# A change to a kernel

A Trainium2 kernel in raw Bass. Each change is traced through the code before it is run; then its result is given, and at the end why.

## The inputs

From the reference program:

~~~python
D_MODEL = 1024
BATCH = 1
SEQ = 1024
DEPTH = 2
GRID_W = 64
CTX_LEN = 256
HEAD_DIM = 64
Q_BLOCK = 128
WINDOW = 128
ROPE_THETA = 10000.0
RMS_EPS = 1e-6
GN_EPS = 64e-5
N_EVEN = (DEPTH + 1) // 2
N_ODD = DEPTH // 2
A_HEADS = D_MODEL // (2 * HEAD_DIM)
A_KV_HEADS = A_HEADS // 4
B_HEADS = D_MODEL // (2 * HEAD_DIM)
B_LORA = 64
A_WIDTH = A_HEADS * HEAD_DIM
A_KV_WIDTH = A_KV_HEADS * HEAD_DIM
B_WIDTH = B_HEADS * HEAD_DIM
B_PROJ = 3 * B_WIDTH + 4 * B_LORA
EVEN_IN = A_WIDTH + 2 * A_KV_WIDTH + B_PROJ + A_WIDTH + B_WIDTH
EVEN_MIX = A_WIDTH + B_WIDTH
C_HEADS = D_MODEL // HEAD_DIM
C_KV_HEADS = C_HEADS // 4
C_WIDTH = C_HEADS * HEAD_DIM
C_KV_WIDTH = C_KV_HEADS * HEAD_DIM
ODD_IN = C_WIDTH + 2 * C_KV_WIDTH + C_WIDTH
kernel_name = 'hybrid_dit_gqa_rwkv7_swa_prefix'
_drawn_inputs = setup_inputs
def setup_inputs(seed: int = 0) -> dict:
    key = jax.random.key(seed)
    ks = jax.random.split(key, 27)
    f32 = jnp.float32
    D = D_MODEL
    def nrm(k, shape, s):
        return jax.random.normal(k, shape, f32) * s
    return {
        'x': nrm(ks[0], (BATCH, SEQ, D), 1.0),
        'c': nrm(ks[1], (BATCH, D), 1.0),
        'ctx': nrm(ks[2], (BATCH, CTX_LEN, D), 1.0),
        'c_ctx': nrm(ks[3], (D,), 1.0),
        'w_mod': nrm(ks[4], (DEPTH, D, 3 * D), 0.5 * D ** -0.5),
        'b_mod': nrm(ks[5], (DEPTH, 3 * D), 0.01),
        'g_pre': 1.0 + nrm(ks[6], (DEPTH, D), 0.05),
        'g_post': 1.0 + nrm(ks[7], (DEPTH, D), 0.05),
        'w_in_even': nrm(ks[8], (N_EVEN, D, EVEN_IN), D ** -0.5),
        'w_out_even': nrm(ks[9], (N_EVEN, EVEN_MIX, D), EVEN_MIX ** -0.5),
        'qn_a': 1.0 + nrm(ks[10], (N_EVEN, HEAD_DIM), 0.05),
        'kn_a': 1.0 + nrm(ks[11], (N_EVEN, HEAD_DIM), 0.05),
        'mu_b': jax.random.uniform(ks[12], (N_EVEN, B_PROJ), f32, 0.1, 0.9),
        'w0_b': nrm(ks[13], (N_EVEN, 2, B_WIDTH), 0.5),
        'w2_b': nrm(ks[14], (N_EVEN, 2, B_LORA, B_WIDTH), B_LORA ** -0.5),
        'a0_b': nrm(ks[15], (N_EVEN, 2, B_WIDTH), 0.5),
        'a2_b': nrm(ks[16], (N_EVEN, 2, B_LORA, B_WIDTH), B_LORA ** -0.5),
        'kk_b': 0.85 + nrm(ks[17], (N_EVEN, B_WIDTH), 0.05),
        'ka_b': 1.0 + nrm(ks[18], (N_EVEN, B_WIDTH), 0.05),
        'rk_b': nrm(ks[19], (N_EVEN, B_HEADS, HEAD_DIM), 0.1),
        'gn_w_b': 1.0 + nrm(ks[20], (N_EVEN, B_WIDTH), 0.05),
        'gn_b_b': nrm(ks[21], (N_EVEN, B_WIDTH), 0.01),
        'w_in_odd': nrm(ks[22], (N_ODD, D, ODD_IN), D ** -0.5),
        'w_out_odd': nrm(ks[23], (N_ODD, C_WIDTH, D), C_WIDTH ** -0.5),
        'qn_c': 1.0 + nrm(ks[24], (N_ODD, HEAD_DIM), 0.05),
        'kn_c': 1.0 + nrm(ks[25], (N_ODD, HEAD_DIM), 0.05),
        'sink_c': nrm(ks[26], (N_ODD, C_HEADS), 0.5),
    }
def setup_inputs(seed=0):
    import zlib
    import numpy as np
    out = dict(_drawn_inputs(seed))
    spreads = {}
    factors = {'g_post': 2.842,
     'qn_a': 8.0,
     'kn_a': 8.0,
     'kk_b': 6.764,
     'ka_b': 2.721,
     'gn_w_b': 4.337,
     'gn_b_b': 8.0,
     'qn_c': 8.0,
     'kn_c': 8.0,
     'sink_c': 8.0}
    for name, (base, spread) in spreads.items():
        noise = np.random.default_rng([zlib.crc32(name.encode()), seed]).standard_normal(out[name].shape)
        drawn = base * np.exp(spread * noise) if base else spread * noise
        out[name] = __import__('jax').numpy.asarray(drawn.astype(out[name].dtype))
    for name, factor in factors.items():
        out[name] = (out[name] * factor).astype(out[name].dtype)
    return out
~~~

## The kernel

This version passes the check below. Parts that the changes do not touch are left out, as marked.

~~~python
from contextlib import ExitStack
import numpy as np
import concourse.bass as bass
from concourse import mybir
F32 = mybir.dt.float32
F32R = mybir.dt.float32r
ALU = mybir.AluOpType
ACT = mybir.ActivationFunctionType
AX = mybir.AxisListType.X
AXS = mybir.AxisListType.XY
P = 128
D = 1024
SEQ = 1024
CTX = 256
TOK = SEQ + CTX
NT = TOK // P
NTX = SEQ // P
NTC = CTX // P
KC = D // P
HD = 64
# ... lines 21 to 26 left out
BW = 512
PAIRS = BW // P
CHUNK = 64
NCH = TOK // CHUNK
BPROJ = 1792
NFC = BPROJ // P
# ... lines 33 to 35 left out
DECAY = float(np.exp(-0.5))
NEG = -1e30
BLK = 256
C_ID = 0
C_ONES = C_ID + P
# ... lines 41 to 70 left out
    even = np.arange(0, P, 2)
# ... lines 72 to 83 left out
class Stage:
    def __init__(self, nc, name):
        self.nc, self.name, self.stack, self.signals = nc, name, ExitStack(), []
    def sb(self, name, shape, dt=F32):
        return self.stack.enter_context(self.nc.sbuf_tensor(f"{self.name}_{name}", shape, dt))
    def ps(self, name, shape):
        return self.stack.enter_context(self.nc.psum_tensor(f"{self.name}_{name}", shape, F32))
    def sem(self, name):
        self.signals.append(self.nc.alloc_semaphore(f"{self.name}_{name}"))
        return self.signals[-1]
    def sems(self, *names):
        return [self.sem(n) for n in names]
# ... lines 96 to 110 left out
def two_slots(eng, n, body):
    def pair(i):
        for s in range(2):
            body(i, s, i * 2 + s)
    if n >= 2:
        loop(eng, n // 2, pair)
    if n % 2:
        body(n // 2, 0, n - 1)
def at(i):
    return bass.ds(i, 1)
def modulation(nc, c, c_ctx, w_mod, b_mod, mod):
    NB = 3 * D // 512
    with Stage(nc, "modulation") as st:
# ... lines 124 to 127 left out
        bias = st.sb("bias", [2, 2, 3 * D])
        res = st.sb("res", [2, 2, 3 * D])
        acc = [st.ps(f"acc{s}", [P, 512]) for s in range(2)]
        loaded, sig, silu, stored = st.sems("loaded", "sig", "silu", "stored")
        w_in, summed, added = (st.sems(f"{n}0", f"{n}1") for n in ("w_in", "summed", "added"))
# ... lines 133 to 135 left out
        with nc.Block() as block:
            @block.sync
            def _(sp):
# ... lines 139 to 144 left out
                def load(i, s, b, l):
                    sp.wait_ge(summed[s], i)
                    sp.dma_start(w[:, s], w_mod[l].rearrange("(k p) n -> p k n", p=P)[:, :, bass.ds(b * 512, 512)]
                                 ).then_inc(w_in[s], 16)
# ... lines 149 to 159 left out
            def _(dve):
# ... lines 161 to 163 left out
                def add(i, s, b, l):
                    dve.wait_ge(summed[s], i + 1)
                    cols = bass.ds(b * 512, 512)
# ... lines 167 to 183 left out
def projected(nc, name, l, src_x, src_ctx, g_pre, mod, w, jobs, gains, consts, mu=None):
# ... lines 185 to 187 left out
    NX, NA, NG = 3, 3, 3
# ... lines 189 to 212 left out
    with Stage(nc, name) as st:
# ... lines 214 to 218 left out
        ident = st.sb("ident", [P, P])
# ... lines 220 to 229 left out
        sq = area[:, NX * D:]
# ... lines 231 to 244 left out
        ms, sw, vt = aux[:, 0], aux[:, 1], aux[:, 2]
# ... lines 246 to 254 left out
        out_stored = st.sems(*(f"out_stored{s}" for s in range(NG)))
        if mu is not None:
# ... lines 257 to 261 left out
            half = st.sb("half", [P, NFC])
            mu_in, mu_done, neared, kept, mixed = st.sems("mu_in", "mu_done", "neared", "kept", "mixed")
# ... lines 264 to 285 left out
        with nc.Block() as block:
            @block.sync
            def _(sp):
                def load_x(t):
                    if t >= NX:
                        sp.wait_ge(scaled, t - NX + 1)
                    src = src_x[t * P:(t + 1) * P] if t < NTX else src_ctx[(t - NTX) * P:(t - NTX + 1) * P]
# ... lines 293 to 325 left out
            def _(act):
                act.wait_ge(readied, 2 if mu is not None else 1)
                def first(t):
# ... lines 329 to 340 left out
                def read(u):
                    _, n = seg(u)
                    src = acc[u % NA][:, 0:n]
# ... lines 344 to 354 left out
                    to = xs[:, xs_rank[u] % 2, 0:n]
# ... lines 356 to 400 left out
            def _(pool):
# ... lines 402 to 405 left out
                def add(t):
# ... lines 407 to 414 left out
                def store_mix(j):
                    m, b = mix_rank[j], jobs[j]["b"]
                    pool.wait_ge(mixed, m + 1)
                    dst = jobs[j]["dst"][b]
# ... lines 419 to 427 left out
                    pool.tensor_tensor(ht[:, k % 2, 0:n], xs[:, xs_rank[u] % 2, 0:n], table[:, job_of(u)["which"], t0:t0 + n],
                                       ALU.mult).then_inc(cosined, 1)
# ... lines 430 to 435 left out
                def store_heads(u):
# ... lines 437 to 439 left out
                    for dst, part, rows_ in job_of(u)["to"](t0, n):
                        src = (hs, ls)[part][rows_, k % 2, 0:n].bitcast(F32)
                        if len(dst.shape) == 3:
                            src = src.rearrange("p (t n) -> p t n", n=P)
# ... lines 444 to 485 left out
            def _(dve):
# ... lines 487 to 490 left out
                def first(t):
# ... lines 492 to 501 left out
                def keep_low(t):
                    part = (slice(None), slice(None), slice(t * P, (t + 1) * P))
                    dve.wait_ge(high, t + 1)
                    dve.tensor_tensor(lo[part], tr[t % 2], hi[part].bitcast(F32), ALU.subtract).then_inc(low, 1)
                def split(j):
                    s = j % 2
                    dve.wait_ge(w_in[s], (j // 2 + 1) * 16)
                    if j >= 2:
                        dve.wait_ge(summed, last_of[j - 2] + 1)
                    dve.tensor_copy(whi[:, s], raw[:, s]).then_inc(w_high, 1)
                    dve.wait_ge(w_high, j + 1)
                    dve.tensor_tensor(wlo[:, s], raw[:, s], whi[:, s].bitcast(F32), ALU.subtract).then_inc(w_low, 1)
                def gate(u):
                    _, n = seg(u)
                    s = out_rank[u] % NG
                    dve.wait_ge(sig, gate_rank[u] + 1)
                    if out_rank[u] >= NG:
                        dve.wait_ge(out_stored[s], out_rank[u] // NG * 16)
                    dve.tensor_tensor(outs[:, s, 0:n], acc[u % NA][:, 0:n], xs[:, xs_rank[u] % 2, 0:n], ALU.mult).then_inc(gated, 1)
                def mix_job(j):
# ... lines 522 to 528 left out
                    dve.scalar_tensor_tensor(mix[:, m % 2], near[:], half[:, b:b + 1], mix[:, m % 2], ALU.mult, ALU.add).then_inc(mixed, 1)
                def refine(u):
# ... lines 531 to 537 left out
                    dve.scalar_tensor_tensor(hz[:, 0, 0:n], ms[:, 0:n], HD * EPS, hz[:, 0, 0:n], ALU.add, ALU.mult).then_inc(halved, 1)
                    dve.wait_ge(halved, k + 1)
                    dve.scalar_tensor_tensor(hr[:, 0, 0:n], hz[:, 0, 0:n], -1.5, hr[:, 0, 0:n], ALU.add, ALU.mult).then_inc(refined, 1)
                def head_low(u):
# ... lines 542 to 546 left out
                    dve.tensor_tensor(ls[:, k % 2, 0:n], ho[:, 0:n], hs[:, k % 2, 0:n].bitcast(F32), ALU.subtract).then_inc(split_lo, 1)
                def norm(u):
# ... lines 549 to 551 left out
                    dve.wait_ge(refined, k + 1)
# ... lines 553 to 563 left out
                first(0)
                split(0)
                first(1)
                split(1)
                if mu is not None:
                    dve.wait_ge(mu_in, 16)
                    dve.tensor_scalar(keep[:], mus[:], -1.0, 1.0, ALU.mult, ALU.add).then_inc(mu_done, 1)
                    dve.tensor_scalar(half[:], mus[:], 0.5, None, ALU.mult).then_inc(mu_done, 1)
                for what, i in order:
                    if what == "T":
                        if i + 2 < NT:
                            first(i + 2)
# ... lines 576 to 591 left out
                    if is_kind(i - 2, "rope"):
                        norm(i - 2)
            @block.tensor
            def _(pe):
                pe.wait_ge(loaded, 128)
                def turn(t):
                    pe.wait_ge(shifted, t + 1)
                    if t >= 2:
                        pe.wait_ge(low, t - 1)
                    for k in range(KC):
                        last = pe.transpose(tr[t % 2][:, k, :], xn[:, t % NX, k * P:(k + 1) * P], ident[:])
                    last.then_inc(turned, 1)
                def product(u):
# ... lines 605 to 607 left out
                    pe.wait_ge(low, min(NT, (t0 + n) // P))
# ... lines 609 to 614 left out
                    split_products(pe, acc[u % NA][:, 0:n], lambda k: whi[:, j % 2, k, :], lambda k: wlo[:, j % 2, k, :],
                                   lambda k: hi[:, k, t0:t0 + n], lambda k: lo[:, k, t0:t0 + n]).then_inc(summed, 1)
                def measure(u):
# ... lines 618 to 621 left out
                    if k >= 1:
                        pe.wait_ge(halved, k)
                    pe.matmul(ms[:, 0:n], block1[:], hsq[:, k % 2, 0:n], start=True, stop=True)
                    pe.matmul(sw[:, 0:n], rot[:, job_of(u)["which"]], xs[:, xs_rank[u] % 2, 0:n], start=True, stop=True).then_inc(measured, 1)
                def turn_back(u):
# ... lines 627 to 629 left out
                    if k >= 1:
                        pe.wait_ge(v_moved, k)
                    for c in range(n // P):
                        last = pe.transpose(vt[:, c * P:(c + 1) * P], xs[:, xs_rank[u] % 2, c * P:(c + 1) * P], ident[:])
                    last.then_inc(v_turned, 1)
                for what, i in order:
                    if what == "T":
                        turn(i)
                        continue
                    if i < NU:
                        product(i)
                    if is_kind(i - 1, "rope"):
                        measure(i - 1)
                    if is_kind(i - 1, "value"):
                        turn_back(i - 1)
def decayed_streams(nc, rkvz, w0, w2, a0, a2, k_k, k_a, r_k, consts, streams, wcs, vtok, bonus):
    SPANS = ((0, 512), (512, 512), (1024, 256))
    with Stage(nc, "decay") as st:
        ones = st.sb("ones", [P, P])
        ident = st.sb("ident", [P, P])
        carry = st.sb("carry", [P, 2, TOK])
        tz = st.sb("tz", [P, TOK])
# ... lines 652 to 849 stand in the diff
    ORDER = ([NTX, NTX + 1] + list(range(NTX)), [NTX + 1, NTX] + list(range(NTX))[::-1])
    with Stage(nc, "scan") as st:
        ident = st.sb("ident", [P, P])
        eye = st.sb("eye", [P, HD])
        gmask = st.sb("gmask", [P, 2, 2, CHUNK])
        lmask = st.sb("lmask", [P, LEVELS + 1, CHUNK])
        state = st.sb("state", [P, 2, 2, 4, HD])
        wend = st.sb("wend", [P, 2, 2, 2, 2, NT])
        L = [st.sb(f"L{s}", [P, 2, 2, 4 * P]) for s in range(2)]
        V = [st.sb(f"V{s}", [P, 2, 2 * P]) for s in range(6)]
        RI = [st.sb(f"RI{s}", [P, NU, P]) for s in range(2)]
        LA = [st.sb(f"LA{s}", [P, NU, 2, HD]) for s in range(2)]
        LB = st.sb("LB", [P, NU, HD])
        DG = st.sb("DG", [P, NU, HD])
        AV = [st.sb(f"AV{s}", [P, NU, P]) for s in range(3)]
        off = [st.sb(f"off{s}", [P, LEVELS, NU, HD]) for s in range(2)]
        X = [st.sb(f"X{s}", [P, NU, HD]) for s in range(2)]
        XT = [st.sb(f"XT{s}", [P, NU, HD]) for s in range(3)]
        Y = [st.sb(f"Y{s}", [P, NU, HD]) for s in range(2)]
        PD = [st.sb(f"PD{s}", [P, NU, P]) for s in range(2)]
        YO = [st.sb(f"YO{s}", [P, 2, 4, HD]) for s in range(2)]
        EQ = [st.sb(f"EQ{s}", [P, NU, P]) for s in range(2)]
        U = [st.sb(f"U{s}", [P, NU, 2, P]) for s in range(4)]
# ... lines 873 to 875 left out
        sums = [st.ps(f"sums{d}", [P, 2, 4, HD]) for d in range(2)]
        ident_in, masks_in, zero_in, wend_in, eyes_in = st.sems("ident_in", "masks_in", "zero_in", "wend_in", "eyes_in")
        (turned, turn_read, gram_in, gram_read, shifted, diagonal, started, off_done, av_in, av_read, x0_in, x0_read,
         p_in, p_read, eq_in, eq_read, z_in, state_new, out_read) = st.sems(
            "turned", "turn_read", "gram_in", "gram_read", "shifted", "diagonal", "started", "off_done", "av_in", "av_read",
            "x0_in", "x0_read", "p_in", "p_read", "eq_in", "eq_read", "z_in", "state_new", "out_read")
        l_in, r_in, stored, y_in, y_read, xy_in, x_less, yx_in, xt_less = (st.sems(f"{n}0", f"{n}1") for n in (
            "l_in", "r_in", "stored", "y_in", "y_read", "xy_in", "x_less", "yx_in", "xt_less"))
        v_in = st.sems(*(f"v_in{s}" for s in range(6)))
        def half_of(c):
            return slice(c * HD, (c + 1) * HD)
        def unit(h, d, g):
# ... lines 888 to 899 left out
        with nc.Block() as block:
            @block.sync
            def _(sp):
                def load_streams(j):
                    s, r = j % 2, j % 2
                    for d in range(2):
                        for g in range(2):
                            sp.dma_start(L[s][:, d, g], streams[d, 2 * r + g, :, tile(j, d)]).then_inc(l_in[s], 16)
                def load_values(j):
                    s, r = j % 6, j % 2
                    for d in range(2):
                        sp.dma_start(V[s][:, d], vtok[tile(j, d) * P:(tile(j, d) + 1) * P, 2 * r * P:2 * (r + 1) * P]
                                     ).then_inc(v_in[s], 16)
                def load_reads(j):
                    s, r = j % 2, j % 2
                    for d in range(2):
                        for g in range(2):
                            for c in range(2):
                                sp.dma_start(
                                    RI[s][half_of(c), unit(0, d, g):NU:4, half_of(c)],
                                    streams[d, 2 * r + g, :, tile(j, d), c * CHUNK:(c + 1) * CHUNK].rearrange(
# ... lines 921 to 927 left out
                sp.dma_start(ident[:], consts[:, C_ID:C_ID + P]).then_inc(ident_in, 16)
                load_streams(0)
                sp.dma_start(gmask[:].rearrange("p a b n -> p (a b n)"), consts[:, C_GRAM:C_GRAM + 4 * CHUNK]).then_inc(masks_in, 16)
                sp.dma_start(lmask[:].rearrange("p a n -> p (a n)"), consts[:, C_HALF:C_HALF + (LEVELS + 1) * CHUNK]
                             ).then_inc(masks_in, 16)
                sp.dma_start(eye[:], consts[:, C_SUM:C_SUM + HD]).then_inc(masks_in, 16)
# ... lines 934 to 936 left out
                for s in range(2):
                    for c in range(2):
                        for h in range(2):
                            for d in range(2):
                                u = unit(h, d, 0)
                                sp.dma_start(RI[s][half_of(c), u:u + 2, half_of(1 - c)],
                                             consts[0:HD, C_ID:C_ID + HD][:, None, :].to_broadcast([HD, 2, HD])).then_inc(eyes_in, 16)
                load_reads(0)
                sp.dma_start(state[:].rearrange("p a b c n -> p (a b c n)"), consts[:, C_ZERO:C_ZERO + 16 * HD]).then_inc(zero_in, 16)
                with nc.allow_non_contiguous_dma(reason="one decay per chunk and feature"):
                    for c in range(2):
                        for d in range(2):
                            for h in range(2):
                                for r in range(2):
                                    for g in range(2):
                                        sp.dma_start(wend[half_of(1 - c), d, r, h, g, :],
                                                     wcs[d][2 * r + g, half_of(h), c]).then_inc(wend_in, 16)
# ... lines 954 to 970 left out
            def _(pool):
                pool.wait_ge(masks_in, 48)
                def masks(j):
                    s = j % 2
                    triangles = LA[s][:, :, 0, :]
                    pool.wait_ge(shifted, j + 1)
# ... lines 977 to 982 left out
                    pool.tensor_tensor(XT[j % 3][:], eye[:, None, :].to_broadcast([P, NU, HD]), DG[:],
                                       ALU.subtract).then_inc(started, 1)
# ... lines 985 to 992 left out
            def _(act):
                def turned_out(j, f):
                    src = gram[:, f % 2].rearrange("p (q h k) -> p h q k", q=4, h=2)
# ... lines 996 to 1000 left out
                    for c in range(2):
                        if f == 0:
                            to = AV[j % 3][half_of(1 - c), :, 0:HD]
                        else:
                            to = U[j % 4][half_of(c), :, f - 1, half_of(1 - c)]
# ... lines 1006 to 1017 left out
                def first(j):
# ... lines 1019 to 1069 left out
            def _(dve):
# ... lines 1071 to 1101 left out
                def read(j, x):
# ... lines 1103 to 1106 left out
                    for d in range(2):
                        half = half_of(1 - (x ^ d))
# ... lines 1109 to 1137 left out
            def _(pe):
# ... lines 1139 to 1155 left out
                def grams(j, d):
# ... lines 1157 to 1161 left out
                    for g in range(2):
                        for b in range(2):
                            for c in range(2):
                                for h in range(2):
                                    x = L[s][half_of(h), d, g].rearrange("p (f n) -> p f n", f=4)
                                    to = (g * 2 + b) * P
# ... lines 1168 to 1170 left out
                def first(j):
# ... lines 1172 to 1225 left out
                def p(j):
                    s = j % 2
                    pe.wait_ge(xt_less[s], climbed(j, LEVELS, LEVELS))
                    for x in range(2):
                        dst = (small, wide)[x][s][:].rearrange("p (u a) n -> p u (a n)", a=2)
# ... lines 1231 to 1235 left out
                def eq_one(j, x, u, c):
                    s = j % 2
                    dst = (small, wide)[x][s][:].rearrange("p (u a) n -> p u (a n)", a=2)
# ... lines 1239 to 1275 left out
                def z(j, x):
# ... lines 1277 to 1284 left out
                    for h in range(2):
                        for g in range(2):
                            for n in range(3):
                                for d in range(2):
                                    u, half = unit(h, d, g), half_of(x ^ d)
                                    for o in range(2):
                                        to, cols = sums[d][half_of(o), x, h * 2 + g, :], half_of(o)
# ... lines 1292 to 1344 left out
def attention(nc, name, qst, kst, vrows, consts, orows, ngroups, units, edge=None, sink=None, prepare=None):
# ... lines 1346 to 1351 left out
    spans = [1 if len(x) < 8 else 2 for x in tiles_of]
# ... lines 1353 to 1367 left out
    with Stage(nc, name) as st:
        ident = st.sb("ident", [P, P])
        ones = st.sb("ones", [P, P])
# ... lines 1371 to 1418 left out
                def load(i):
                    u, s = units[i], i % NSLOT
                    if i >= NSLOT:
                        sp.wait_ge(turned_in, base[i - NSLOT + 1])
                    src = qst[u["tile"], u["group"]]
                    sp.dma_start(Q[:, s].bitcast(F32), src).then_inc(q_in[s], 16)
                    sp.dma_start(QM[0:HD, s].bitcast(F32), src[0:HD]).then_inc(qm_in[s], 16)
# ... lines 1426 to 1643 left out
def closing(nc, name, l, orows, gates, tiles, sides, w_hi, w_lo, consts, g_post, mod, rwkv=None):
# ... lines 1645 to 1647 left out
    NL, NG = 4, 3
    with Stage(nc, name) as st:
        ident = st.sb("ident", [P, P])
# ... lines 1651 to 1663 left out
        (loaded, readied, gained, multiplied, turned, high, low, summed, squared, rooted, inverted, scaled, added) = st.sems(
            "loaded", "readied", "gained", "multiplied", "turned", "high", "low", "summed", "squared", "rooted", "inverted",
            "scaled", "added")
# ... lines 1667 to 1694 left out
                def load(i):
                    t, s = tiles[i], i % NL
                    if i >= NL:
                        sp.wait_ge(turned, i - NL + 1)
                    if rwkv:
                        for d in range(2):
                            sp.dma_start(y[:, s, d * BW:(d + 1) * BW], ydir[d][t * P:(t + 1) * P]).then_inc(y_in[s], 16)
                        sp.dma_start(v[:, s], vtok[t * P:(t + 1) * P]).then_inc(y_in[s], 16)
                        sp.dma_start(bo[:, s], bonus[:, :, t * P:(t + 1) * P].rearrange("q p n -> p q n")).then_inc(y_in[s], 16)
                    sp.dma_start(o[:, s, 0:OW], orows[t * P:(t + 1) * P]).then_inc(o_in[s], 16)
# ... lines 1705 to 1787 left out
                def bonus_of(i):
                    s = i % NL
                    pool.wait_ge(y_in[s], (i // NL + 1) * 64)
                    pool.wait_ge(bon_read, i + 1)
                    pool.tensor_tensor(heads_of(v[:, s], 8), heads_of(v[:, s], 8),
                                       bsum[:, i % 2, :, None].to_broadcast([P, 8, HD]), ALU.mult).then_inc(bonused, 1)
                    pool.wait_ge(bonused, i + 1)
                    pool.tensor_tensor(v[:, s], v[:, s], gb[:], ALU.add).then_inc(v_done, 1)
# ... lines 1796 to 1924 left out
    rkvz = scratch("rkvz", NFC, P, TOK)
    streams = scratch("streams", 2, PAIRS, P, NT, 4 * P)
    wcs, vtok = scratch("wcs", 2, PAIRS, P, 2, NT), scratch("vtok", TOK, BW)
    bonus, ydir = scratch("bonus", PAIRS, P, TOK), scratch("ydir", 2, TOK, BW)
# ... lines 1929 to 1934 left out
    x, ctx, consts = a["x"][0], a["ctx"][0], a["consts"]
# ... lines 1936 to 2011 left out
~~~

## The check

Each version is built for the chip and then run in the instruction-level simulator with its race detector on. The run must end, and the outputs must be finite and agree with the reference within bounds. A version can fail by a data race, a semaphore race, a deadlock, NaN or inf, wrong values, a read of memory that it has not written, or a refusal by the build. The simulator fills memory that was never written with NaN and refuses most reads of bytes that still belong to an earlier tile. The race detector takes semaphore waits and drains, with what follows from them, as order. Queue order serves between TensorE's matmuls and transposes, except in the row-tile case below; on another engine it does not order a compute instruction's write after an earlier compute instruction's read, whatever the distance. It also counts as data races, when nothing orders them, two engines on one PSUM bank and 32-partition quadrant, reads included; two matmuls from different row tiles of one tiling mode into one bank and quadrant; and two Pool instructions in which different Q7 cores both read or both write the same 16 partitions, the cores being counted from each operand's start partition. A wait on an engine's compute instruction covers its earlier compute instructions. Most reads of SBUF or PSUM bytes last written under another tensor's name are refused, padding included.

## Change 1, to the kernel above

~~~diff
--- before.py
+++ after.py
@@ -652,198 +652,248 @@
         za = st.sb("za", [P, TOK])
         w0c = st.sb("w0c", [P, 2, PAIRS])
         a0c = st.sb("a0c", [P, 2, PAIRS])
-        kkc, kac, rkc, kan = (st.sb(n, [P, PAIRS]) for n in ("kkc", "kac", "rkc", "kan"))
+        kkc, kac, rkc, kan, kkn = (st.sb(n, [P, PAIRS]) for n in ("kkc", "kac", "rkc", "kan", "kkn"))
         rkv = st.sb("rkv", [P, 2, 3, TOK])
         w2s = st.sb("w2s", [P, 2, P])
         a2s = st.sb("a2s", [P, 2, P])
         sq = st.sb("sq", [P, TOK])
         norm = st.sb("norm", [P, TOK])
         kk = st.sb("kk", [P, TOK])
-        sig, rate, cum, before, e_in, e_to, e_from = (
-            st.sb(n, [P, TOK]) for n in ("sig", "rate", "cum", "before", "e_in", "e_to", "e_from"))
+        root = st.sb("root", [P, TOK])
+        rate, sig, cum, before, e_in, e_to, e_from = (
+            st.sb(n, [P, TOK]) for n in ("rate", "sig", "cum", "before", "e_in", "e_to", "e_from"))
         b_, km = st.sb("b", [P, TOK]), st.sb("km", [P, 2, TOK])
-        out = st.sb("out", [P, NT, 4 * P])
-        tot = st.sb("tot", [P, 2, NT])
+        out = st.sb("out", [P, 2, NT, 4 * P])
+        tot = st.sb("tot", [P, 2, 2, NT])
         vt = st.sb("vt", [P, NT, P])
         bon = st.sb("bon", [P, TOK])
         even = st.ps("even", [P, 3 * 512])
         odd = st.ps("odd", [P, 3 * 512])
-        loaded, ready, zin, tanhed = st.sems("loaded", "ready", "zin", "tanhed")
+        loaded, ready, prepared, zin, tanhed = st.sems("loaded", "ready", "prepared", "zin", "tanhed")
         rkv_in = st.sems("rkv_in0", "rkv_in1")
+        out_stored, tot_stored = (st.sems(f"{n}0", f"{n}1") for n in ("out_stored", "tot_stored"))
+        (squared, even_in, odd_in, even_read, odd_read, clamped, rooted, halved, newton, refined, unit, summed, shifted, exp_in,
+         exp_to, exp_from, mixed, km_done, b_made, r_done, a_done, k_done, b_done, totals, bon_sum, bon_done, bon_stored,
+         v_stored) = st.sems(
+            "squared", "even_in", "odd_in", "even_read", "odd_read", "clamped", "rooted", "halved", "newton", "refined", "unit",
+            "summed", "shifted", "exp_in", "exp_to", "exp_from", "mixed", "km_done", "b_made", "r_done", "a_done", "k_done",
+            "b_done", "totals", "bon_sum", "bon_done", "bon_stored", "v_stored")
         def by_tile(ap):
             return ap.rearrange("p (t n) -> p t n", n=P)
-        names = ("squared", "even_in", "odd_in", "even_read", "odd_read", "clamped", "inverted", "unit",
-                 "rated", "summed", "shifted", "exp_in", "exp_to", "exp_from", "r_done", "a_done", "mixed", "km_done",
-                 "k_done", "b_made", "b_done", "totals", "out_stored", "bon_sum", "bon_done", "bon_stored",
-                 "sig_used", "v_stored", "tot_stored")
-        S = {n: st.sem(n) for n in names}
         with nc.Block() as block:
             @block.sync
             def _(sp):
-                sp.dma_start(ones[:], consts[:, C_ONES:C_ONES + P]).then_inc(loaded, 16)
-                sp.dma_start(ident[:], consts[:, C_ID:C_ID + P]).then_inc(loaded, 16)
-                sp.dma_start(tz[:], rkvz[12]).then_inc(zin, 16)
-                sp.dma_start(za[:], rkvz[13]).then_inc(loaded, 16)
+                def load(b):
+                    s, cols = b % 2, slice(b * P, (b + 1) * P)
+                    if b >= 2:
+                        sp.wait_ge(bon_done, b - 1)
+                    sp.dma_start(rkv[:, s, 1], rkvz[b + PAIRS]).then_inc(rkv_in[s], 16)
+                    sp.dma_start(w2s[:, s], w2.rearrange("d r n -> (d r) n")[:, cols]).then_inc(rkv_in[s], 16)
+                    sp.dma_start(a2s[:, s], a2.rearrange("d r n -> (d r) n")[:, cols]).then_inc(rkv_in[s], 16)
+                    for n in (0, 2):
+                        sp.dma_start(rkv[:, s, n], rkvz[b + n * PAIRS]).then_inc(rkv_in[s], 16)
                 with nc.allow_non_contiguous_dma(reason="columns of 512 values"):
+                    for dst, src in ((kkc, k_k), (kac, k_a), (rkc, r_k)):
+                        sp.dma_start(dst[:], src.rearrange("(c p) -> p c", p=P)).then_inc(loaded, 16)
                     for d in range(2):
                         sp.dma_start(w0c[:, d], w0[d].rearrange("(c p) -> p c", p=P)).then_inc(loaded, 16)
                         sp.dma_start(a0c[:, d], a0[d].rearrange("(c p) -> p c", p=P)).then_inc(loaded, 16)
-                    for dst, src in ((kkc, k_k), (kac, k_a), (rkc, r_k)):
-                        sp.dma_start(dst[:], src.rearrange("(c p) -> p c", p=P)).then_inc(loaded, 16)
-                def load(i, s, b):
-                    sp.wait_ge(S["bon_done"], i * 2)
-                    cols = bass.ds(b * P, P)
-                    sp.dma_start(w2s[:, s], w2.rearrange("d r n -> (d r) n")[:, cols]).then_inc(rkv_in[s], 16)
-                    sp.dma_start(a2s[:, s], a2.rearrange("d r n -> (d r) n")[:, cols]).then_inc(rkv_in[s], 16)
-                    for n in range(3):
-                        sp.dma_start(rkv[:, s, n], rkvz[at(b + n * PAIRS)].rearrange("a p n -> (a p) n")
-                                     ).then_inc(rkv_in[s], 16)
-                two_slots(sp, PAIRS, load)
+                sp.dma_start(ones[:], consts[:, C_ONES:C_ONES + P]).then_inc(loaded, 16)
+                sp.dma_start(tz[:], rkvz[12]).then_inc(zin, 16)
+                sp.dma_start(za[:], rkvz[13]).then_inc(loaded, 16)
+                sp.dma_start(ident[:], consts[:, C_ID:C_ID + P]).then_inc(loaded, 16)
+                for b in range(PAIRS):
+                    load(b)
             @block.scalar
             def _(act):
+                def norm_of(b):
+                    s = b % 2
+                    act.wait_ge(rkv_in[s], b // 2 * 80 + 80)
+                    if b >= 1:
+                        act.wait_ge(refined, b)
+                    act.activation(sq[:], rkv[:, s, 1], ACT.Square, scale=kkc[:, b:b + 1]).then_inc(squared, 1)
+                    act.wait_ge(clamped, b + 1)
+                    if b >= 1:
+                        act.wait_ge(unit, b)
+                    act.activation(root[:], norm[:], ACT.Abs_reciprocal_sqrt).then_inc(rooted, 1)
+                    act.wait_ge(rooted, b + 1)
+                    act.activation(sq[:], root[:], ACT.Square, scale=0.5 ** 0.5).then_inc(halved, 1)
+                def gates_of(b, d):
+                    n = 2 * b + d
+                    act.wait_ge(odd_in, b * 3 + d + 1)
+                    if n >= 1:
+                        act.wait_ge(shifted, n)
+                    act.activation(rate[:], odd[:, 0:TOK], ACT.Sigmoid, bias=w0c[:, d, b:b + 1]).then_inc(odd_read, 1)
+                    act.wait_ge(even_in, b * 3 + d + 2)
+                    if n >= 1:
+                        act.wait_ge(mixed, n)
+                    act.activation(sig[:], even[:, 0:TOK], ACT.Sigmoid, bias=a0c[:, d, b:b + 1]).then_inc(even_read, 1)
+                def exponentials(b, d):
+                    n = 2 * b + d
+                    act.wait_ge(summed, n + 1)
+                    if n >= 1:
+                        act.wait_ge(r_done, n)
+                    act.activation(e_to[:], cum[:], ACT.Exp, scale=-DECAY).then_inc(exp_to, 1)
+                    if n >= 1:
+                        act.wait_ge(b_done, n)
+                    act.activation(e_from[:], cum[:], ACT.Exp, scale=DECAY).then_inc(exp_from, 1)
+                    act.wait_ge(shifted, n + 1)
+                    if n >= 1:
+                        act.wait_ge(a_done, n)
+                    act.activation(e_in[:], before[:], ACT.Exp, scale=-DECAY).then_inc(exp_in, 1)
+                    act.wait_ge(exp_to, n + 1)
+                    if n >= 2:
+                        act.wait_ge(tot_stored[d], b * 16)
+                    first = CHUNK - 1 if d == 0 else 0
+                    act.activation(tot[:, d].rearrange("p c t -> p t c"), e_to[:, first::CHUNK].rearrange("p (t c) -> p t c", c=2),
+                                   ACT.Copy).then_inc(totals, 1)
+                    act.wait_ge(totals, n + 1)
+                    act.dma_start(wcs[d][b], tot[:, d]).then_inc(tot_stored[d], 16)
                 act.wait_ge(zin, 16)
                 act.activation(tz[:], tz[:], ACT.Tanh).then_inc(tanhed, 1)
-                act.wait_ge(ready, 4)
-                def step(i, s, b):
-                    act.wait_ge(rkv_in[s], i * 80 + 80)
-                    act.wait_ge(S["even_in"], b * 3)
-                    act.activation(sq[:], rkv[:, s, 1], ACT.Square, scale=kkc[:, at(b)]).then_inc(S["squared"], 1)
-                    act.wait_ge(S["even_in"], b * 3 + 1)
-                    act.wait_ge(S["unit"], b)
-                    act.activation(norm[:], even[:, 0:TOK], ACT.Sqrt).then_inc(S["even_read"], 1)
-                    for d in range(2):
-                        n = b * 2 + d
-                        act.wait_ge(S["odd_in"], b * 3 + d + 1)
-                        act.wait_ge(S["b_made"], n)
-                        act.activation(rate[:], odd[:, 0:TOK], ACT.Sigmoid, bias=w0c[:, d, at(b)]).then_inc(S["odd_read"], 1)
-                        act.wait_ge(S["even_in"], b * 3 + d + 2)
-                        act.wait_ge(S["mixed"], n)
-                        act.activation(sig[:], even[:, 0:TOK], ACT.Sigmoid, bias=a0c[:, d, at(b)]).then_inc(S["even_read"], 1)
-                        act.wait_ge(S["summed"], n + 1)
-                        act.wait_ge(S["r_done"], n)
-                        act.activation(e_to[:], cum[:], ACT.Exp).then_inc(S["exp_to"], 1)
-                        act.wait_ge(S["b_done"], n)
-                        act.activation(e_from[:], cum[:], ACT.Exp, scale=-1.0).then_inc(S["exp_from"], 1)
-                        act.wait_ge(S["shifted"], n + 1)
-                        act.wait_ge(S["a_done"], n)
-                        act.activation(e_in[:], before[:], ACT.Exp).then_inc(S["exp_in"], 1)
-                        act.wait_ge(S["exp_to"], n + 1)
-                        act.wait_ge(S["tot_stored"], n * 16)
-                        first = CHUNK - 1 if d == 0 else 0
-                        act.activation(tot[:].rearrange("p c t -> p t c"), e_to[:, first::CHUNK].rearrange("p (t c) -> p t c", c=2),
-                                       ACT.Copy).then_inc(S["totals"], 1)
-                        act.wait_ge(S["totals"], n + 1)
-                        act.dma_start(wcs[d][at(b)].rearrange("a p c t -> (a p) c t"), tot[:]).then_inc(S["tot_stored"], 16)
-                    act.wait_ge(S["odd_in"], b * 3 + 3)
-                    act.wait_ge(S["v_stored"], b * 16)
-                    act.activation(vt[:].rearrange("p t n -> p (t n)"), odd[:, 0:TOK], ACT.Copy).then_inc(S["odd_read"], 1)
-                    act.wait_ge(S["odd_read"], b * 3 + 3)
-                    act.dma_start(vtok.rearrange("(t p) n -> p t n", p=P)[:, :, bass.ds(b * P, P)], vt[:]
-                                  ).then_inc(S["v_stored"], 16)
-                two_slots(act, PAIRS, step)
-                act.wait_ge(S["v_stored"], PAIRS * 16)
-                act.wait_ge(S["tot_stored"], PAIRS * 32)
+                act.wait_ge(loaded, 160)
+                norm_of(0)
+                for b in range(PAIRS):
+                    gates_of(b, 0)
+                    exponentials(b, 0)
+                    gates_of(b, 1)
+                    exponentials(b, 1)
+                    act.wait_ge(odd_in, b * 3 + 3)
+                    if b >= 1:
+                        act.wait_ge(v_stored, b * 16)
+                    act.activation(vt[:].rearrange("p t n -> p (t n)"), odd[:, 0:TOK], ACT.Copy).then_inc(odd_read, 1)
+                    act.wait_ge(odd_read, b * 3 + 3)
+                    act.dma_start(vtok.rearrange("(t p) n -> p t n", p=P)[:, :, b * P:(b + 1) * P], vt[:]).then_inc(v_stored, 16)
+                    if b + 1 < PAIRS:
+                        norm_of(b + 1)
+                act.wait_ge(v_stored, PAIRS * 16)
+                for d in range(2):
+                    act.wait_ge(tot_stored[d], PAIRS * 16)
             @block.gpsimd
             def _(pool):
                 pool.memset(carry[:], 1.0).then_inc(ready, 1)
+                pool.wait_ge(ready, 1)
+                pool.memset(carry[:, 0, ::CHUNK], 0.0).then_inc(ready, 1)
                 pool.wait_ge(ready, 2)
-                pool.memset(carry[:, 0, ::CHUNK], 0.0).then_inc(ready, 1)
                 pool.memset(carry[:, 1, CHUNK - 1::CHUNK], 0.0).then_inc(ready, 1)
-                def step(i, s, b):
+                for b in range(PAIRS):
                     for d in range(2):
-                        n = b * 2 + d
-                        pool.wait_ge(rkv_in[s], i * 80 + 80)
-                        pool.wait_ge(S["exp_to"], n + 1)
-                        pool.wait_ge(S["out_stored"], n * 16)
-                        pool.tensor_tensor(out[:, :, 0:P], by_tile(rkv[:, s, 0]), by_tile(e_to[:]), ALU.mult).then_inc(S["r_done"], 1)
-                        pool.wait_ge(S["r_done"], n + 1)
-                        pool.wait_ge(S["a_done"], n + 1)
-                        pool.wait_ge(S["k_done"], n + 1)
-                        pool.wait_ge(S["b_done"], n + 1)
-                        pool.dma_start(streams[d][at(b)].rearrange("a p t n -> (a p) t n"), out[:]
-                                       ).then_inc(S["out_stored"], 16)
-                    pool.wait_ge(S["bon_done"], b + 1)
-                    pool.dma_start(bonus[at(b)].rearrange("a p n -> (a p) n"), bon[:]).then_inc(S["bon_stored"], 16)
-                two_slots(pool, PAIRS, step)
-                pool.wait_ge(S["out_stored"], PAIRS * 32)
-                pool.wait_ge(S["bon_stored"], PAIRS * 16)
+                        n = 2 * b + d
+                        pool.wait_ge(r_done, n + 1)
+                        pool.wait_ge(a_done, n + 1)
+                        pool.wait_ge(k_done, n + 1)
+                        pool.wait_ge(b_done, n + 1)
+                        pool.dma_start(streams[d][b], out[:, d]).then_inc(out_stored[d], 16)
+                    pool.wait_ge(bon_done, b + 1)
+                    pool.dma_start(bonus[b], bon[:]).then_inc(bon_stored, 16)
+                for d in range(2):
+                    pool.wait_ge(out_stored[d], PAIRS * 16)
+                pool.wait_ge(bon_stored, PAIRS * 16)
             @block.vector
             def _(dve):
-                dve.wait_ge(loaded, 16 * 10)
-                dve.tensor_scalar(kan[:], kac[:], -1.0, 1.0, ALU.mult, ALU.add).then_inc(ready, 1)
-                dve.wait_ge(ready, 4)
-                def step(i, s, b):
-                    k = rkv[:, s, 1]
-                    dve.wait_ge(rkv_in[s], i * 80 + 80)
-                    dve.wait_ge(S["even_read"], b * 3 + 1)
-                    dve.tensor_scalar(norm[:], norm[:], 1e-12, None, ALU.max).then_inc(S["clamped"], 1)
-                    dve.wait_ge(S["clamped"], b + 1)
-                    dve.reciprocal(norm[:], norm[:]).then_inc(S["inverted"], 1)
-                    dve.wait_ge(S["inverted"], b + 1)
-                    dve.scalar_tensor_tensor(kk[:], k, kkc[:, at(b)], norm[:], ALU.mult, ALU.mult).then_inc(S["unit"], 1)
-                    for d in range(2):
-                        n = b * 2 + d
-                        back = slice(None, None, 1 if d == 0 else -1)
-                        dve.wait_ge(S["odd_read"], b * 3 + d + 1)
-                        dve.tensor_scalar(rate[:], rate[:], -DECAY, None, ALU.mult).then_inc(S["rated"], 1)
-                        dve.wait_ge(S["rated"], n + 1)
-                        dve.wait_ge(S["exp_from"], n)
-                        dve.tensor_tensor_scan(cum[:, back], carry[:, d, back], rate[:, back], 0.0,
-                                               ALU.mult, ALU.add).then_inc(S["summed"], 1)
-                        dve.wait_ge(S["summed"], n + 1)
-                        dve.wait_ge(S["exp_in"], n)
-                        dve.tensor_tensor(before[:], cum[:], rate[:], ALU.subtract).then_inc(S["shifted"], 1)
-                        dve.wait_ge(S["even_read"], b * 3 + d + 2)
-                        if d == 0:
-                            dve.wait_ge(S["bon_sum"], b)
-                        dve.tensor_scalar(km[:, d], sig[:], kac[:, at(b)], kan[:, at(b)],
-                                          ALU.mult, ALU.add).then_inc(S["mixed"], 1)
-                        dve.wait_ge(S["mixed"], n + 1)
-                        dve.wait_ge(S["unit"], b + 1)
-                        dve.tensor_tensor(b_[:], kk[:], sig[:], ALU.mult).then_inc(S["b_made"], 1)
-                        dve.tensor_tensor(km[:, d], km[:, d], k, ALU.mult).then_inc(S["km_done"], 1)
-                        dve.wait_ge(S["exp_in"], n + 1)
-                        dve.wait_ge(S["out_stored"], n * 16)
-                        dve.tensor_tensor(out[:, :, P:2 * P], by_tile(kk[:]), by_tile(e_in[:]), ALU.mult).then_inc(S["a_done"], 1)
-                        dve.wait_ge(S["km_done"], n + 1)
-                        dve.wait_ge(S["exp_from"], n + 1)
-                        dve.tensor_tensor(out[:, :, 3 * P:4 * P], by_tile(km[:, d]), by_tile(e_from[:]), ALU.mult).then_inc(S["k_done"], 1)
-                        dve.wait_ge(S["b_made"], n + 1)
-                        last = dve.tensor_tensor(out[:, :, 2 * P:3 * P], by_tile(b_[:]), by_tile(e_from[:]), ALU.mult)
-                        last.then_inc(S["b_done"], 1)
-                    dve.wait_ge(S["bon_stored"], b * 16)
-                    dve.wait_ge(S["km_done"], b * 2 + 2)
-                    dve.tensor_tensor(bon[:], km[:, 0], km[:, 1], ALU.add).then_inc(S["bon_sum"], 1)
-                    dve.wait_ge(S["bon_sum"], b + 1)
-                    dve.wait_ge(S["r_done"], b * 2 + 2)
-                    dve.wait_ge(S["odd_in"], b * 3 + 3)
-                    dve.scalar_tensor_tensor(bon[:], rkv[:, s, 0], rkc[:, at(b)], bon[:], ALU.mult, ALU.mult
-                                             ).then_inc(S["bon_done"], 1)
-                two_slots(dve, PAIRS, step)
+                def clamp(b):
+                    dve.wait_ge(even_in, b * 3 + 1)
+                    if b >= 1:
+                        dve.wait_ge(newton, b)
+                    dve.tensor_scalar(norm[:], even[:, 0:TOK], 1e-24, None, ALU.max).then_inc(clamped, 1)
+                def unit_keys(b):
+                    dve.wait_ge(halved, b + 1)
+                    dve.tensor_tensor(norm[:], norm[:], sq[:], ALU.mult).then_inc(newton, 1)
+                    dve.wait_ge(newton, b + 1)
+                    dve.scalar_tensor_tensor(sq[:], norm[:], -1.5, root[:], ALU.add, ALU.mult).then_inc(refined, 1)
+                    dve.wait_ge(refined, b + 1)
+                    dve.scalar_tensor_tensor(kk[:], rkv[:, b % 2, 1], kkn[:, b:b + 1], sq[:], ALU.mult, ALU.mult).then_inc(unit, 1)
+                def sums(b, d):
+                    n = 2 * b + d
+                    back = slice(None, None, 1 if d == 0 else -1)
+                    dve.wait_ge(odd_read, b * 3 + d + 1)
+                    if n >= 1:
+                        dve.wait_ge(exp_from, n)
+                    dve.tensor_tensor_scan(cum[:, back], carry[:, d, back], rate[:, back], 0.0, ALU.mult, ALU.add).then_inc(summed, 1)
+                    dve.wait_ge(summed, n + 1)
+                    if n >= 1:
+                        dve.wait_ge(exp_in, n)
+                    dve.tensor_tensor(before[:], cum[:], rate[:], ALU.subtract).then_inc(shifted, 1)
+                def products(b, d):
+                    n, s, to = 2 * b + d, b % 2, out[:, d]
+                    dve.wait_ge(even_read, 2 * b + d + 1)
+                    dve.wait_ge(unit, b + 1)
+                    dve.tensor_tensor(b_[:], kk[:], sig[:], ALU.mult).then_inc(b_made, 1)
+                    if d == 0 and b >= 1:
+                        dve.wait_ge(bon_sum, b)
+                    dve.tensor_scalar(km[:, d], sig[:], kac[:, b:b + 1], kan[:, b:b + 1], ALU.mult, ALU.add).then_inc(mixed, 1)
+                    dve.wait_ge(mixed, n + 1)
+                    dve.tensor_tensor(km[:, d], km[:, d], rkv[:, s, 1], ALU.mult).then_inc(km_done, 1)
+                    if b >= 1:
+                        dve.wait_ge(out_stored[d], b * 16)
+                    dve.wait_ge(exp_to, n + 1)
+                    dve.tensor_tensor(to[:, :, 0:P], by_tile(rkv[:, s, 0]), by_tile(e_to[:]), ALU.mult).then_inc(r_done, 1)
+                    dve.wait_ge(exp_from, n + 1)
+                    dve.wait_ge(b_made, n + 1)
+                    dve.tensor_tensor(to[:, :, 2 * P:3 * P], by_tile(b_[:]), by_tile(e_from[:]), ALU.mult).then_inc(b_done, 1)
+                    dve.wait_ge(km_done, n + 1)
+                    dve.tensor_tensor(to[:, :, 3 * P:4 * P], by_tile(km[:, d]), by_tile(e_from[:]), ALU.mult).then_inc(k_done, 1)
+                    dve.wait_ge(exp_in, n + 1)
+                    dve.tensor_tensor(to[:, :, P:2 * P], by_tile(kk[:]), by_tile(e_in[:]), ALU.mult).then_inc(a_done, 1)
+                def bonus_of(b):
+                    if b >= 1:
+                        dve.wait_ge(bon_stored, b * 16)
+                    dve.tensor_tensor(bon[:], km[:, 0], km[:, 1], ALU.add).then_inc(bon_sum, 1)
+                    dve.wait_ge(bon_sum, b + 1)
+                    dve.wait_ge(odd_in, b * 3 + 3)
+                    dve.scalar_tensor_tensor(bon[:], rkv[:, b % 2, 0], rkc[:, b:b + 1], bon[:], ALU.mult, ALU.mult).then_inc(bon_done, 1)
+                dve.wait_ge(loaded, 160)
+                dve.tensor_scalar(kan[:], kac[:], -1.0, 1.0, ALU.mult, ALU.add).then_inc(prepared, 1)
+                dve.tensor_scalar(kkn[:], kkc[:], -1.0, None, ALU.mult).then_inc(prepared, 1)
+                dve.wait_ge(prepared, 2)
+                dve.wait_ge(ready, 3)
+                clamp(0)
+                sums(0, 0)
+                unit_keys(0)
+                for b in range(PAIRS):
+                    products(b, 0)
+                    sums(b, 1)
+                    products(b, 1)
+                    if b + 1 < PAIRS:
+                        clamp(b + 1)
+                    bonus_of(b)
+                    if b + 1 < PAIRS:
+                        sums(b + 1, 0)
+                        unit_keys(b + 1)
             @block.tensor
             def _(pe):
-                pe.wait_ge(loaded, 16 * 10)
-                pe.wait_ge(tanhed, 1)
+                pe.wait_ge(loaded, 160)
                 def spans(out_, lhs, rhs):
                     for t0, n in SPANS:
                         last = pe.matmul(out_[:, t0:t0 + n], lhs, rhs[:, t0:t0 + n], start=True, stop=True)
                     return last
-                def step(i, s, b):
-                    pe.wait_ge(S["squared"], b + 1)
-                    pe.wait_ge(S["even_read"], b * 3)
-                    spans(even, ones[:], sq).then_inc(S["even_in"], 1)
-                    pe.wait_ge(rkv_in[s], i * 80 + 80)
+                def squares(b):
+                    pe.wait_ge(squared, b + 1)
+                    if b >= 1:
+                        pe.wait_ge(even_read, b * 2)
+                    spans(even, ones[:], sq).then_inc(even_in, 1)
+                def loras(b, d):
+                    half, s = slice(d * HD, (d + 1) * HD), b % 2
+                    pe.wait_ge(rkv_in[s], b // 2 * 80 + 80)
+                    if b >= 1 or d >= 1:
+                        pe.wait_ge(odd_read, b * 3 + d)
+                    spans(odd, w2s[half, s], tz[half]).then_inc(odd_in, 1)
+                    if d == 0:
+                        pe.wait_ge(clamped, b + 1)
+                    else:
+                        pe.wait_ge(even_read, b * 2 + 1)
+                    spans(even, a2s[half, s], za[half]).then_inc(even_in, 1)
+                pe.wait_ge(tanhed, 1)
+                squares(0)
+                for b in range(PAIRS):
                     for d in range(2):
-                        half = slice(d * HD, (d + 1) * HD)
-                        pe.wait_ge(S["odd_read"], b * 3 + d)
-                        spans(odd, w2s[half, s], tz[half]).then_inc(S["odd_in"], 1)
-                        pe.wait_ge(S["even_read"], b * 3 + d + 1)
-                        spans(even, a2s[half, s], za[half]).then_inc(S["even_in"], 1)
-                    pe.wait_ge(S["odd_read"], b * 3 + 2)
+                        loras(b, d)
+                    pe.wait_ge(odd_read, b * 3 + 2)
                     for t in range(NT):
-                        last = pe.transpose(odd[:, t * P:(t + 1) * P], rkv[:, s, 2, t * P:(t + 1) * P], ident[:])
-                    last.then_inc(S["odd_in"], 1)
-                two_slots(pe, PAIRS, step)
+                        last = pe.transpose(odd[:, t * P:(t + 1) * P], rkv[:, b % 2, 2, t * P:(t + 1) * P], ident[:])
+                    last.then_inc(odd_in, 1)
+                    if b + 1 < PAIRS:
+                        squares(b + 1)
 def chunked_scan(nc, streams, wcs, vtok, consts, ydir):
     NU = 8
     NG = NT * 2
~~~

### Trace

1. Hunks in order.
- Buffers: `kkn`, `root` are new; `out` and `tot` gain a direction axis.
- Semaphores: the dict `S` becomes named semaphores. `out_stored` and `tot_stored` become pairs; `prepared`, `rooted`, `halved`, `newton`, `refined` are new; `rated`, `inverted`, `sig_used` go.
- SP: loads unrolled and reordered.
- Act: `norm_of`, `gates_of`, `exponentials`; square root replaced by `Abs_reciprocal_sqrt`; the DECAY factor moves into the exponential scales.
- Pool: the r product leaves, DMAs remain.
- DVE: `clamp`, `unit_keys`, `sums`, `products`, `bonus_of`, with b product now before k product and a product last.
- PE: `squares(b + 1)` at the tail of iteration b; `even_read` now counts two per b.

2. Space. A [P, TOK] fp32 tile is 5120 bytes per partition. The total is about 177.5 KB, with `out` at 40960, `rkv` at 30720 and eleven single work tiles (`sq`, `norm`, `kk`, `root`, seven more) at 56320. The Trainium skill's SBUF page gives about 208 KiB usable. PSUM holds six banks, as before.

3. Load counts. `loaded` receives 3 + 4 + ones, za, ident = 10 DMAs, so 160; the waits say 160. `rkv_in[s]` receives five DMAs, 80 per block. Act and PE wait `b // 2 * 80 + 80`: 80, 80, 160, 160. DVE no longer waits on it. Its first read of `rkv` is in `unit_keys`, after `halved >= b + 1`, and Act issued that after its own full wait of 80. `load(2)` waits `bon_done >= 1`, and `bonus_of(0)` waited `odd_in >= 3`, whose PE instruction follows both loras. Thus the slot is free, and no waiter on 80 remains pending when the count moves.

4. Setup. Three memsets are chained by `ready` 1 and 2, and DVE waits 3. `kan` and `kkn` are waited by `prepared` 2. Both are written before use.

5. Even banks. Increments for b: squares 3b+1, lora 0 3b+2, lora 1 3b+3. Reads: clamp waits 3b+1, sig waits 3b+d+2. Lora 0 overwrites after `clamped >= b + 1`, lora 1 after `even_read >= 2b + 1`, squares(b) after `2b`. For b=2: squares waits 4, and sig reads for b=0,1 give exactly 4. No two engines meet in these banks. The matmuls with rows 0-63 and rows 64-127 are separated by those reads too.

6. Odd banks. Lora (b,d) waits `odd_read >= 3b+d`, transposes wait 3b+2, Act reads after 3b+d+1 and 3b+3. For b=3 the values are 9, 10, 11 against increments 10, 11, 12. The sequence is consistent.

7. `sq` has Act, PE and DVE users. Does `norm_of(b)` overwrite it while `unit` of b-1 still reads it, given only `wait_ge(refined, b)`? `refined` precedes that read, so it does not cover it. However, Act passed `wait_ge(r_done, n)` in `exponentials(b-1, 1)`, n = 2b-1. That r product is in `products(b-1, 0)`, issued after `unit_keys(b-1)`, so the wait covers the read. The halving write of `sq` follows `clamped >= b + 1`, which follows PE's read of the squares. The DVE rewrite waits `newton`.

8. `norm` and `root`. Clamp(b) writes `norm`; the last DVE reader, `refined` of b-1, was waited in `unit_keys`, and Act's reading was covered by `halved`. `root` is rewritten after `unit >= b`, past its reader.

9. `e_from`. The b product now precedes the k product, while Act waits only `b_done >= n` before rewriting. Can the k product of n-1 still be reading? In the same `exponentials(n)` Act has already passed `wait_ge(summed, n + 1)`. Scan n is issued in `sums(n)`, after the whole of `products(n-1)`. A wait on it covers the k product. For n=1: products(0,0), then scan giving `summed` 2, then the write. For n=2: products(0,1), clamp(1), bonus, scan giving 3. Closed in each case.

10. `e_to` is covered by the same wait, and its Act reader (the totals copy) by `wait_ge(totals, n + 1)`. `e_in` waits `a_done >= n`.

11. `cum`. Scan n overwrites what the subtraction of n-1 reads on the same engine; queue order does not suffice. `exp_from >= n` does not cover the subtraction. But `odd_read` for n comes from an Act sigmoid issued after `wait_ge(shifted, n)`, so the chain holds. `before` waits `exp_in >= n`. `rate` is rewritten only after `shifted >= n`, past both readers.

12. `sig`, `b_`, `km`, `kk`. Act rewrites `sig` after `mixed >= n`, which also covers the earlier `b_made` read. On DVE, `b_` is rewritten after the intervening `wait_ge(summed, n + 1)`, covering the b product of n-1. `kk` at b+1 is written after `sums(b + 1, 0)`, whose own wait covers the last a product. `km` in place waits `mixed`, the k product waits `km_done`, and the next block waits `bon_sum`.

13. Stores. Pool sends `out[:, d]` after all four done counts n+1, and DVE refills after `out_stored[d] >= b * 16`. `tot[:, d]` uses the same per-direction count, and `vt` and `bon` wait their stores. Each store semaphore has one DMA in flight. The shapes [P, NT, 4P] and [P, 2, NT] match `streams[d][b]` and `wcs[d][b]`.

14. Deadlock walk.
- Start: Act squares, PE squares, DVE clamp gives `clamped` 1, Act halves. PE lora gives `odd_in` 1, Act rate, DVE scan; unit keys; products need exponentials 0, whose waits are scan and shift.
- n=1: sigmoid needs `mixed` 1, exponentials need r, b, a at 1, all from products 0.
- Turn to b=1: DVE stands at clamp(1); Act reaches `norm_of(1)` without needing anything beyond it, since `refined` 1 and `unit` 1 exist. PE squares(1) needs `even_read` 2.
- Block 2's load needs `bon_done` 1 and block 3's needs 2, each issued by DVE before the clamp that depends on it.
- No cycle; the last block skips clamp, sums and squares consistently.

15. Values. With y the approximate root and x the clamped sum, halved gives y²/2, newton gives xy²/2, refined gives (xy²/2 - 1.5)y = -y'. `kkn` is -kkc, so the sign returns. Clamp 1e-24 on the sum equals 1e-12 on the root, and y near 1e12 squares safely in fp32. cum is now the positive sum, with `scale=-DECAY`, `DECAY`, `-DECAY`: the same exponentials. The largest exponent is about 64·0.607 = 39, finite. The Trainium skill's ScalarE page warns of accuracy for `Rsqrt` and `Reciprocal`; it does not say anything about `Abs_reciprocal_sqrt`. The Newton step squares its relative error down.

16. Operands. DVE reads PSUM as one fp32 input, Pool only memsets and issues DMAs, and all new DVE inputs start at partition 0. Nothing here is illegal.

17. No fault was found. The riskiest new access is the rewrite of `e_from` behind the swapped products, closed by `act.wait_ge(summed, n + 1)`. What remains is the build's acceptance of the new activation function and its accuracy. The forecast is a pass.

Verdict before the run: it passes the check (chance of passing: 90 in 100).

### Result

The version passed the check. It also gave the right result on a Trainium2 chip.

## Why change 1 passed

A near version failed with a data race:

~~~text
RaceCondition: Single-core race (core 0)
WRITE(decay_sig) without proper synchronization with prior op READ(decay_sig) which is DVE instruction #245, but this WRITE is only synchronized with DVE instructions through #244.
Prior Instruction I-4694 : DVE TensorScalarPtr out=[dt.float32@decay_km_set:[[2560, 128], [1, 1280]]] in=[dt.float32@decay_sig_set:[[1280, 128], [1, 1280]], dt.float32@decay_kac_set:[[4, 128], [1, 1]], dt.float32@decay_kan_set:[[4, 128], [1, 1]]] op0=AluOpType.mult reverse0=False op1=AluOpType.add reverse1=False apply_transpose=False is_tensor_scalar_addr=False is_scalar_tensor_tensor=False is_tensor_tensor_scan=False negate_second_output=False  update:S[decay_mixed]++1
[cut]
~~~

From that version to this one:

~~~diff
--- before.py
+++ after.py
@@ -727,5 +727,5 @@
                     act.wait_ge(even_in, b * 3 + d + 2)
                     if n >= 1:
-                        act.wait_ge(b_made, n)
+                        act.wait_ge(mixed, n)
                     act.activation(sig[:], even[:, 0:TOK], ACT.Sigmoid, bias=a0c[:, d, b:b + 1]).then_inc(even_read, 1)
                 def exponentials(b, d):
~~~

Each direction rewrites the single buffer `sig` on Act while DVE reads it twice in `products`. Change 1 reversed those reads: `b_[:]` from `kk[:]` and `sig[:]` (`b_made`) now comes first, and the `km[:, d]` `tensor_scalar` (`mixed`) second. It also dropped Act's old wait `act.wait_ge(S["b_made"], n)` before the `rate` sigmoid, which had covered the later reader in the old order.

The line that keeps the rewrite right is `act.wait_ge(mixed, n)` in `gates_of`. The later reader signals `mixed`, and by the stated check a wait on an engine's compute instruction covers its earlier compute instructions, so both reads are closed.

The near version waited `b_made` there. Its message names the write of `decay_sig` against DVE #245, the TensorScalarPtr that updates `decay_mixed`, with order only through #244, likely the `b_made` product.

Nothing else closes it for d = 1. `shifted >= n` comes from `sums`, before those products, and the second lora waits only `odd_read` and `even_read`, which are Act counts, and the load count `rkv_in[s]`, which the first lora had already waited for. For d = 0 with b ≥ 1, `act.wait_ge(clamped, b + 1)` in `norm_of` already follows both reads. The exposed writes are therefore n = 1, 3, 5, 7. The pair reported is likely n = 1, the first of these.

The trace in hindsight. The forecast was right. Step 12 decided it: `sig` is rewritten after `mixed >= n`, "which also covers the earlier `b_made` read". That is the very wait the near version lacked.

Step 17 ranked the `e_from` rewrite as riskiest. Its closing line, `act.wait_ge(summed, n + 1)`, does hold, and the passing run reported no race there; but the failing run bears only on `sig`, and no run shown removes the line that guards `e_from`.

The space sum recounts to 177456 bytes, and `loaded` to 160.

The result settles the two doubts left open in step 17: the build accepts `ACT.Abs_reciprocal_sqrt`, and its accuracy after the refinement step suffices in the simulator and in the reported chip run.

To carry over. When a change reorders two reads of a buffer that another engine rewrites, check that the rewriter waits on the semaphore of whichever read is now issued last, or on that of a later compute instruction of the same engine, or is ordered after that read by what follows from other waits or drains, and look for a removed wait that used to cover it.
